# A change to a kernel

A Trainium2 kernel in raw Bass. Each change is traced through the code before it is run; then its result is given, and at the end why.

## The inputs

From the reference program:

~~~python
D_MODEL = 1024
BATCH = 1
SEQ = 256
DEPTH = 2
N_MIXERS = 2
N_SSD_LAYERS = (DEPTH + N_MIXERS - 1) // N_MIXERS
N_MLA_LAYERS = DEPTH // N_MIXERS
N_SUBLAYERS = 3
D_FF = 2816
FFN_RES_WEIGHT = 0.5
NORM_EPS = 1e-6
SSD_EXPAND = 2
D_INNER = SSD_EXPAND * D_MODEL
SSD_HEAD_DIM = 64
SSD_HEADS = D_INNER // SSD_HEAD_DIM
SSD_GROUPS = 8
SSD_HEADS_PER_GROUP = SSD_HEADS // SSD_GROUPS
SSD_STATE = 128
SSD_CONV = 5
SSD_CHUNK = 128
SSD_CONV_CH = D_INNER + 2 * SSD_GROUPS * SSD_STATE
SSD_IN = D_INNER + SSD_CONV_CH + 2 * SSD_HEADS
SSD_NORM_GROUP = D_INNER // SSD_GROUPS
MLA_HEADS = 16
MLA_Q_LORA = 384
MLA_KV_LORA = 256
MLA_NOPE = 64
MLA_ROPE = 32
MLA_V = 64
MLA_QK = MLA_NOPE + MLA_ROPE
MLA_IN = MLA_Q_LORA + MLA_KV_LORA + MLA_ROPE
ROPE_THETA = 10000.0
ATTN_Q_BLOCK = 128
MAX_POS_OFFSET = 1024
MIX_WIDTH = D_MODEL
RWKV_WIDTH = MIX_WIDTH // 2
HEAD_SIZE = 64
RWKV_HEADS = RWKV_WIDTH // HEAD_SIZE
DECAY_LORA = 64
AAA_LORA = 64
MV_LORA = 32
GATE_LORA = 128
def setup_inputs(seed=0):
    out = dict(first_inputs(seed))
    for name, value in second_inputs(seed + 1).items():
        if name != "x":
            out[name + "_2"] = value
    return out
def setup_inputs(seed=0):
    import zlib
    import numpy as np
    out = dict(_drawn_inputs(seed))
    spreads = {}
    factors = {'ssd_conv_b': 4.225,
     'ssd_d': 7.223,
     'mla_q_norm_g': 8.0,
     'mla_kv_norm_g': 4.238,
     'mla_q_head_g': 8.0,
     'mla_k_head_g': 8.0,
     'ada_b_2': 5.023,
     'ln1_g_2': 8.0,
     'w_up_2': 64.0,
     'a0_2': 6.565,
     'a_up_2': 7.354,
     'vres_down_2': 8.0,
     'vres_mu_2': 8.0,
     'vres_v0_2': 34.729,
     'vres_up_2': 8.0,
     'k_k_2': 64.0,
     'k_a_2': 8.0,
     'r_k_2': 7.165,
     'lnx_g_2': 64.0,
     'lnx_b_2': 64.0,
     'pool_scale_2': 64.0,
     'ln2_g_2': 64.0,
     'lnf_g_2': 31.035,
     'w0_2': 8.0,
     'peer_q_2': 4.028,
     'peer_keys_2': 4.54,
     'peer_u_2': 4.454,
     'peer_v_2': 3.638}
    for name, (base, spread) in spreads.items():
        noise = np.random.default_rng([zlib.crc32(name.encode()), seed]).standard_normal(out[name].shape)
        drawn = base * np.exp(spread * noise) if base else spread * noise
        out[name] = jnp.asarray(drawn.astype(out[name].dtype))
    for name, factor in factors.items():
        out[name] = (out[name] * factor).astype(out[name].dtype)
    return out
~~~

## The kernel

This version passes the check below. Parts that the changes do not touch are left out, as marked.

~~~python
from contextlib import ExitStack
import numpy as np
import concourse.bass as bass
from concourse import mybir
F32 = mybir.dt.float32
F32R = mybir.dt.float32r
BF16 = mybir.dt.bfloat16
I32 = mybir.dt.int32
U32 = mybir.dt.uint32
ALU = mybir.AluOpType
ACT = mybir.ActivationFunctionType
AX = mybir.AxisListType
P = 128
D = 1024
T = 256
DT = D // P
TT = T // P
FF = 2816
FT = FF // P
EPS = 1e-6
SSD_HEADS, SSD_GROUPS, DIN = 32, 8, 2048
ZT, XBCT = DIN // P, 4096 // P
CONV = 5
MH, NOPE, ROPE, QK, MV = 16, 64, 32, 96, 64
# ... lines 25 to 27 left out
CH = 64
# ... lines 29 to 32 left out
PH, NK, TOPK = 8, 128, 16
NSUB = 10
RING = 4
MORE = 8
STEP = 8
WS = 4
MOD_GROUPS = {0: (1, 2), 2: (3, 4), 3: (5, 6), 5: (7, 8, 9)}
MOD_RING = 4
NEG = -1e30
def stream_plan():
    base, n = {}, 0
    def add(name, count):
        nonlocal n
        base[name] = n
# ... lines 47 to 57 left out
    for l in range(2):
        add(("mix_in", l), 18 + l)
        add(("mix_out", l), DT)
        add(("peer_q", l), 2 * PH)
# ... lines 62 to 74 stand in the diff
        before.append(last[s])
        last[s] = n
    return slot, held, before
SLOT, HELD, BEFORE = ring_plan()
def ssd_order():
    xbc, z = iter(range(XBCT)), iter(range(ZT))
    order = [("dt", 0)]
    for _ in range(4):
# ... lines 83 to 85 left out
    return order, [p for p, (kind, _) in enumerate(order) if kind == "xbc"]
SSD_ORDER, SSD_X = ssd_order()
def split_plan():
    order = [BASE["ffn", f] + k for f in range(4) for k in range(3 * FT)]
# ... lines 90 to 97 left out
IN_PARTS = (0, 1, 2, 3, 5, 6, 7, 8, 9)
# ... lines 99 to 111 left out
def w_groups(n):
    if not FIRST_W <= n < LAST_W:
        return range(0)
# ... lines 115 to 121 stand in the diff
    for name, k in [
        ("c", 8), ("c_2", 8), ("norm_g", 48), ("b_mod", 144), ("ada_b", 96), ("ln1", 16), ("ln2", 16), ("lnf", 8),
# ... lines 124 to 161 left out
def build(nc, stream, mods, cols_d, consts_d, x_d, pos_d, wuq_d, wukv_d, keys_d, pool_d, lora_d, gup_d, vup_d, acts_d, out_d):
    with ExitStack() as ctx:
        def sb(name, shape, dt=F32):
            return ctx.enter_context(nc.sbuf_tensor(name, shape, dt))
        sem = {n: ctx.enter_context(nc.semaphore(n)) for n in SIGNALS}
# ... lines 167 to 174 left out
        with nc.sbuf_tensor("arena", [P, 128, 256], F32) as AR:
# ... lines 176 to 180 left out
        h, (h_lo,) = sb_twice("h", [P, DT, T], [([P, DT, T], F32R)])
        hh, (h_hi,) = sb_twice("hh", [P, DT, T], [([P, DT, T], F32R)])
# ... lines 183 to 185 left out
        ident, ones, iota, half = (kept[:, i * P:(i + 1) * P] for i in range(4))
# ... lines 187 to 189 left out
        modc = sb("modc", [P, NSUB, 24])
        omk = sb("one_minus_k_a", [P, 8])
        work, (_, gat_lo) = sb_twice("work", [P, 2048], [([P, 1024], F32), ([P, 4, T], F32R)])
        small, (gat_hi, _) = sb_twice("small", [P, 5, T], [([P, 4, T], F32R), ([P, T], F32)])
        ijg, rs, rv = small[:, 0:3, :], small[:, 3, :], small[:, 4, :]
        PS = ctx.enter_context(nc.psum_tensor("psum", [P, 8, 512], F32))
# ... lines 196 to 208 left out
        def col(name, k=0, n=1):
            return cols[:, COLS[name] + k:COLS[name] + k + n]
# ... lines 211 to 219 left out
        EV, n_ev = {}, 0
        for name, count in (("ssd_in", len(SSD_ORDER)), ("mla_in", 6), (("mix_in", 0), 18),
                            (("peer_q", 0), 16), (("mix_in", 1), 19), (("peer_q", 1), 16)):
            EV[name] = n_ev
            n_ev += count
        PRIME = 4
        MODSUM = AR[:, 66:102, :].rearrange("p a b -> p (a b)").rearrange("p (n k) -> p n k", n=9)
        MODRING = [AR[:, a:a + 4, :].rearrange("p a b -> p (a b)") for a in (22, 26, 106, 110)]
# ... lines 228 to 233 left out
        EXB = words(16, 25).rearrange("p (a b) -> p a b", a=3)
# ... lines 235 to 240 left out
        DT0, DT1, GN_T = (AR[:, 120 + i, :] for i in range(3))
# ... lines 242 to 247 stand in the diff
        WUKV = AR[:, 50:66, :].rearrange("p a b -> p (a b)").rearrange("p (k n) -> p k n", k=2)
# ... lines 249 to 257 left out
        STAT = AR[:, 30, :]
# ... lines 259 to 264 left out
        at = 0
# ... lines 266 to 292 left out
        QP = AR[:, 0:16, :]
# ... lines 294 to 307 left out
        def _(sp):
# ... lines 309 to 323 left out
                    sp.wait_ge(sem["block_used"], BEFORE[n] + 1)
# ... lines 325 to 333 left out
            sp.wait_ge(sem["out_ready"], DT)
# ... lines 335 to 337 left out
        def _(pe):
# ... lines 339 to 355 stand in the diff
                    mm = pe.matmul(PS[:, 2, 0:T], ones, SQ[:, d, :], start=(d == 0), stop=(d == DT - 1))
                mm.then_inc(sem["norm_sum"], 1)
            def h_in(s):
                pe.wait_ge(sem["h_ready"], 8 * s + 8)
            def open_acc():
                for b in range(4):
                    pe.matmul(PS[:, 4 + b, :], zeros[:, :], rep(zeros[:, :], 4), start=True, stop=False, skip_group_check=True)
            def parts(n, i=0):
# ... lines 364 to 376 stand in the diff
                        mm = pe.matmul(acc[:, d, :], lhs[:, d, :], rhs, start=False, stop=False, skip_group_check=True)
# ... lines 378 to 390 stand in the diff
                    pe.wait_ge(sem["gate_lo"], GATES["ffn", f] + j + 1)
                    rows_in_parts(w, wl, gat_hi[:, j % 2, :], gat_lo[:, j % 4, :])
            def project(first, count, ev, width=P, rows=0):
                if ev + PRIME > 0:
                    pe.wait_ge(sem["proj_evac"], ev + PRIME)
                def one(k, i):
                    w = arrived(first + k, i)
                    pe.wait_ge(sem["proj_evac"], i * 8 + (ev + k - 1 + PRIME))
# ... lines 399 to 401 left out
                    mm.then_inc(sem["block_used"], 1)
# ... lines 403 to 408 left out
            def out_project(first, rhs, ktiles=8):
                for d in range(DT):
                    for b in range(ktiles // 8):
# ... lines 412 to 415 left out
                        mm.then_inc(sem["block_used"], 1)
            def ssd():
                b0, ev, last = BASE["ssd_in"], EV["ssd_in"] + PRIME, len(SSD_ORDER)
                def turn_x(q):
                    pe.wait_ge(sem["conv_silu"], 16 + 4 * q + 4)
                    for tt in range(TT):
                        pe.wait_ge(sem["ssd_xtok"], 1 if q == 0 else 2 * q + tt)
# ... lines 423 to 435 stand in the diff
                            mm = pe.transpose(PS[:, 4, tt * 64:(tt + 1) * 64], DT0[0:64, tt * P:(tt + 1) * P], ident[0:64, 0:64])
# ... lines 437 to 445 left out
                        mm.then_inc(sem["ssd_cb"], 1)
# ... lines 447 to 456 stand in the diff
                    elif hd == 2:
                        pe.wait_ge(sem["proj_evac"], ev + last)
                    for k, (rows, to) in enumerate(((hd, slice(0, T)), (32 + hd, slice(T, 2 * T)))):
                        pe.matmul(PS[:, bank(hd), to], OHB[:, rows:rows + 1].to_broadcast([P, P]), SFR,
                                  start=k == 0, stop=False, skip_group_check=True)
                    pe.matmul(PS[:, bank(hd), 0:P], IDB[:, :], CMB[:, 0:P], start=False, stop=False, skip_group_check=True)
                    pe.matmul(PS[:, bank(hd), 3 * P:4 * P], IDB[:, :], CMB[:, P:2 * P], start=False, stop=False, skip_group_check=True)\
                        .then_inc(sem["ssd_seg"], 1)
# ... lines 465 to 467 left out
                        .then_inc(sem["ssd_seg"], 1)
                def outputs(hd):
# ... lines 470 to 473 left out
                    o, m, at = PS[r:r + 64, 6 + pair % 2, :], MB[:, hd % 2, :], slice(hd * 64, (hd + 1) * 64)
# ... lines 475 to 485 left out
                arguments(0)
# ... lines 487 to 498 stand in the diff
                squares(SSD_GROUPS - 1).then_inc(sem["ssd_ysum"], 1)
                pe.wait_ge(sem["ssd_inv"], 1)
                for g in range(SSD_GROUPS):
                    q, a = g // 2, g % 2
                    r = slice(32 * q, 32 * q + 32)
                    pe.matmul(PS[:, q, a * T:(a + 1) * T], ident[r, 32 * q + a:32 * q + a + 1].to_broadcast([32, P]), rs[r, :],
                              start=True, stop=True, skip_group_check=True).then_inc(sem["ssd_bc"], 1)
                first = [parts(BASE["ssd_out"] + d) for d in range(3)]
                for k in range(8):
                    pe.wait_ge(sem["ssd_ylo"], k + 1)
                    for d, (w, wl) in enumerate(first):
                        for j, (lhs, rhs) in enumerate(((w, YHI), (w, YLO), (wl, YHI))):
                            mm = pe.matmul(acc[:, d, :], lhs[:, k, :], rhs[:, k, :], start=d % 2 == 0 and k == 0 and j == 0, stop=False,
                                           skip_group_check=True)
                        if k == 7:
                            mm.then_inc(sem["block_used"], 1)
# ... lines 515 to 523 left out
                        mm.then_inc(sem["block_used"], 1)
            def mla():
# ... lines 526 to 529 left out
                pe.wait_ge(sem["proj_evac"], EV["mla_in"] + 5 + PRIME)
                for d in range(DT):
                    mm = pe.matmul(PS[64:96, 1, 0:T], w[:, d, 0:ROPE], h[:, d, :], start=(d == 0), stop=(d == DT - 1))
                mm.then_inc(sem["block_used"], 1)
# ... lines 534 to 611 left out
# ... lines 612 to 622 stand in the diff
# ... lines 623 to 657 left out
                pe.wait_ge(sem["proj_evac"], EV["mix_in", l] + 16 + L + PRIME)
# ... lines 659 to 797 left out
            def turned(bank, src):
                for m in range(4):
                    mm = pe.transpose(PS[:, bank, m * P:(m + 1) * P], src(m), ident)
# ... lines 801 to 810 stand in the diff
# ... lines 811 to 841 left out
                with pe.Fori(0, NK // 4) as i:
                    for k in range(4):
                        w, wl = parts(v0 + k, i)
# ... lines 845 to 858 stand in the diff
                for s, stage in ((3 * i, lambda: ffn(3 * i, 2 * i)), (3 * i + 1, ssd if i == 0 else mla),
                                 (3 * i + 2, lambda: ffn(3 * i + 2, 2 * i + 1))):
# ... lines 861 to 868 left out
        def _(act):
            chain = [0]
            def link(ins):
                chain[0] += 1
                ins.then_inc(sem["act_chain"], 1)
                act.wait_ge(sem["act_chain"], chain[0])
            def ready(n, i=0):
                act.wait_ge(sem["block_used"], i * STEP + (n + 1))
# ... lines 877 to 884 left out
            def shift(s):
                for d in range(DT):
                    act.wait_ge(sem["norm_scaled"], 8 * s + d + 1)
                    to = h_hi if s in IN_PARTS else h
                    act.activation(to[:, d, :], h[:, d, :], ACT.Identity, bias=modc[:, s, d:d + 1], scale=1.0)\
                       .then_inc(sem["h_ready"], 1)
            def split_hi(n, i=0):
                act.wait_ge(slot_full[SLOT[n]], i * 16 + HELD[n] * 16)
                if LAST_OF_SLOT[n] is not None:
                    act.wait_ge(sem["block_used"], i * 4 + (LAST_OF_SLOT[n] + 1))
# ... lines 895 to 902 stand in the diff
                    act.activation(sil[:, k % 4, :], PS[:, k % 2, 0:T], ACT.Silu).then_inc(sem["ffn_silu"], 1)
                    split_hi(base + 2 * k + 5)
                def gate_hi(j):
                    act.wait_ge(sem["ffn_a"], FT * f + j + 1)
                    act.activation(gat_hi[:, j % 2, :], ATF[:, j, :], ACT.Copy).then_inc(sem["gate_hi"], 1)
                gate_hi(0)
                gate_hi(1)
                for j in range(FT - 2):
                    ready(base + 2 * FT + j)
                    gate_hi(j + 2)
                    if j + 4 + 2 * FT < 3 * FT:
# ... lines 914 to 921 stand in the diff
                    act.activation(XBC[:, j, :], CVA[:, xi % 4, :], ACT.Silu, bias=col("conv_b", j), scale=1.0)\
                       .then_inc(sem["conv_silu"], 1)
                def x_out(q):
                    for tt in range(TT):
                        i = 2 * q + tt
                        act.wait_ge(sem["ssd_tr"], 2 + i)
                        act.activation(XTOK[:, tt, 512 * q:512 * (q + 1)], PS[:, 4 + tt, :], ACT.Copy).then_inc(sem["ssd_xtok"], 1)
                for p, (kind, k) in enumerate(SSD_ORDER):
                    ready(b0 + p)
                    bank = PS[:, p % 4, 0:T]
# ... lines 932 to 935 left out
                        act.activation(Z[:, k, :], bank, ACT.Silu).then_inc(sem["proj_evac"], 1)
# ... lines 937 to 945 left out
                        act.wait_ge(sem["proj_evac"], EV["ssd_in"] + 1 + PRIME)
# ... lines 947 to 967 left out
# ... lines 968 to 983 stand in the diff
                main(0)
                for hd in range(SSD_HEADS):
# ... lines 986 to 990 left out
                act.activation(rs, PS[:, 0, 0:T], ACT.Sqrt, bias=eps[:, 0:1], scale=1.0 / 256).then_inc(sem["ssd_rs"], 1)
                act.activation(rv, PS[:, 0, 0:T], ACT.Identity, bias=eps[:, 0:1], scale=1.0 / 256).then_inc(sem["ssd_rs"], 1)
# ... lines 993 to 999 left out
            def mla():
# ... lines 1001 to 1004 left out
                       .then_inc(sem["proj_evac"], 1)
                ready(b0 + 5)
                act.activation(KPE[64:96, :], PS[64:96, 1, 0:T], ACT.Copy).then_inc(sem["proj_evac"], 1)
                act.wait_ge(sem["proj_evac"], EV["mla_in"] + 6 + PRIME)
# ... lines 1009 to 1040 left out
                for n in range(MH + 1):
                    if n < MH:
# ... lines 1043 to 1045 left out
                        for q in range(TT):
                            e = act.activation(PROB[:, n % 2, q, :], PS[:, n % 2, q * T:(q + 1) * T], ACT.Exp,
                                               bias=STAT[:, 8 * n + 2 + q:8 * n + 3 + q], scale=QK ** -0.5,
                                               accum_out=STAT[:, 8 * n + 4 + q:8 * n + 5 + q])
                        e.then_inc(sem["mla_exp"], 1)
                    if n >= 1:
# ... lines 1052 to 1054 left out
                        act.activation(flat(PT[:, (n - 1) % 2, :, :]), PS[:, 2 + (n - 1) % 2, :], ACT.Copy)\
# ... lines 1056 to 1063 stand in the diff
                        e = act.activation(out[:, m, :], src[:, m, :], func, scale=col(name, 4 * l + m))
                    return e
                def evac_turned(bank, to):
# ... lines 1067 to 1073 stand in the diff
                        if p >= 4:
                            act.wait_ge(sem["rw_shift"], shifted + p - 3)
                        act.activation(ZPAD[:, p % 4, 1:1 + T], bank, ACT.Copy).then_inc(sem["proj_evac"], 1)
# ... lines 1077 to 1082 left out
                    elif p == L + 3:
                        act.wait_ge(sem["rw_lora"], 3 * l + 1)
                        for m in range(4):
                            e = act.activation(LD[:, m, :], PS[:, 2 + m // 2, (m % 2) * T:(m % 2 + 1) * T], ACT.Sigmoid,
                                               bias=col("w0", 4 * l + m), scale=1.0)
# ... lines 1088 to 1169 left out
                act.activation(flat(YR[:, 0:2, :]), PS[:, 2, :], ACT.Copy).then_inc(sem["rw_act"], 1)
# ... lines 1171 to 1173 left out
                act.wait_ge(sem["rw_dve"], dve_step("gnvar", l))
# ... lines 1175 to 1185 stand in the diff
                    o = SC[:, n // 4, 4 * (n % 4):4 * (n % 4) + 4, :]
                    act.activation(flat(o), PS[:, 4 + n % 4, :], ACT.Copy).then_inc(sem["pe_scev"], 1)
# ... lines 1188 to 1209 left out
                    act.wait_ge(sem["block_used"], i * 4 + (v0 + k - 3))
# ... lines 1211 to 1218 left out
            act.sem_inc(sem["proj_evac"], PRIME)
            act.wait_ge(sem["inits"], 4)
# ... lines 1221 to 1227 stand in the diff
                elif s == 1:
# ... lines 1229 to 1237 left out
        def _(dve):
            chain = [0]
            def link(ins):
                chain[0] += 1
                ins.then_inc(sem["dve_chain"], 1)
                dve.wait_ge(sem["dve_chain"], chain[0])
            def ready(n):
                dve.wait_ge(sem["block_used"], n + 1)
# ... lines 1246 to 1256 left out
            def first_products():
                dve.wait_ge(sem["cond_ready"], 1)
                for n in range(24):
# ... lines 1260 to 1262 left out
                    if d == 0:
                        ins = dve.tensor_scalar(out, w, cond[:, 0:1], None, ALU.mult)
                    else:
                        dve.wait_ge(sem["block_used"], n)
                        ins = dve.scalar_tensor_tensor(out, w, cond[:, d:d + 1], out, ALU.mult, ALU.add)
                    ins.then_inc(sem["block_used"], 1)
            def mod_products(f, m):
                t, d = divmod(m, 8)
                n = 24 * (MOD_GROUPS[f][0] - 1) + m
                c, slot, out = cond[:, (0 if MOD_GROUPS[f][t // 3] < 6 else 8) + d:][:, 0:1], MODRING[n % MOD_RING], MODSUM[:, t, :]
                dve.wait_ge(mod_full[n % MOD_RING], (n // MOD_RING + 1) * 16)
                if d == 0:
                    ins = dve.tensor_scalar(out, slot, c, None, ALU.mult)
                else:
# ... lines 1277 to 1302 stand in the diff
                       .then_inc(sem["x_upd"], 1)
            def split_lo(n, i=0):
                dve.wait_ge(sem["block_hi"], i * 4 + (NTH[n] + 1))
                dve.tensor_tensor(low(n), raw(n), whi[:, NTH[n] % WS, :].bitcast(F32), ALU.subtract)\
                   .then_inc(sem["block_lo"], 1)
            def rest_of_h(s):
                for d in range(DT):
                    dve.wait_ge(sem["h_ready"], 8 * s + d + 1)
                    dve.scalar_tensor_tensor(h_lo[:, d, :], h[:, d, :], modc[:, s, d:d + 1], h_hi[:, d, :].bitcast(F32), ALU.add,
                                             ALU.subtract).then_inc(sem["h_lo"], 1)
# ... lines 1313 to 1335 stand in the diff
                       .then_inc(sem["gate_lo"], 1)
                gate_lo(0)
                gate_lo(1)
                for j in range(FT - 2):
                    gate_lo(j + 2)
                    if j + 4 + 2 * FT < 3 * FT:
                        split_lo(base + 2 * FT + j + 4)
                    products(2 * FT + j)
# ... lines 1344 to 1352 stand in the diff
                    for k, j in enumerate((0, 1, 3, 4)):
                        if k:
                            dve.wait_ge(sem["conv_step"], 4 * xi + k)
                        to, at = (slice(2 - j, T), slice(0, T - 2 + j)) if j < 2 else (slice(0, T + 2 - j), slice(j - 2, T))
                        dve.scalar_tensor_tensor(o[:, to], src[:, at], col("conv_w", CONV * tile + j), o[:, to], ALU.mult, ALU.add)\
                           .then_inc(sem["conv_step"], 1)
                for p, (kind, k) in enumerate(SSD_ORDER):
# ... lines 1360 to 1365 stand in the diff
                    elif p == 8:
# ... lines 1367 to 1397 left out
                    dve.wait_ge(sem["ssd_exp"], hd + 1)
# ... lines 1399 to 1424 left out
            def mla():
# ... lines 1426 to 1493 left out
                        dve.tensor_copy(OT[:, p, :], PS[:, 4 + p % 2, 0:T]).then_inc(sem["mla_oev"], 1)
# ... lines 1495 to 1503 stand in the diff
                    n = order[p]
                    if not 14 <= n < 18:
# ... lines 1506 to 1510 left out
                        dve.wait_ge(sem["proj_evac"], EV["mix_in", l] + p + 1 + PRIME)
                        link(dve.tensor_tensor(dif, z[:, 0:T], z[:, 1:1 + T], ALU.subtract))
# ... lines 1513 to 1518 stand in the diff
                        for m in range(2 * (p - L - 4), 2 * (p - L - 4) + 2):
# ... lines 1520 to 1630 left out
# ... lines 1631 to 1638 stand in the diff
                done, spent = [3], [0.0]
# ... lines 1640 to 1740 left out
                        dve.wait_ge(sem["block_used"], i * 4 + (v0 + k - 3))
# ... lines 1742 to 1763 left out
# ... lines 1764 to 1775 stand in the diff
# ... lines 1776 to 1784 left out
        def _(pool):
            chain = [0]
            def link(ins):
                chain[0] += 1
                ins.then_inc(sem["pool_chain"], 1)
                pool.wait_ge(sem["pool_chain"], chain[0])
# ... lines 1791 to 1800 left out
                        pool.wait_ge(sem["mod_acc"], i * MOD_RING + (first + slot + 1))
# ... lines 1802 to 1810 left out
            pool.wait_ge(sem["h_ready"], 16)
# ... lines 1812 to 1821 left out
            pool.wait_ge(sem["proj_evac"], EV["mla_in"] + 6 + PRIME)
# ... lines 1823 to 1852 left out
                pool.wait_ge(sem["proj_evac"], EV["mix_in", l] + 16 + L + PRIME)
# ... lines 1854 to 1862 left out
                pool.wait_ge(sem["proj_evac"], EV["mix_in", l] + 16 + L + PRIME)
# ... lines 1864 to 1901 left out
    before, upto = i[:, None] < i[None, :], i[:, None] <= i[None, :]
# ... lines 1903 to 1939 left out
    first = {"z": 0, "xbc": ZT, "dt": ZT + XBCT}
# ... lines 1941 to 1957 left out
    parts = {
        "c": _columns(a["c"], 8), "c_2": _columns(a["c_2"], 8), "norm_g": _columns(a["norm_g"], 48),
        "b_mod": _columns(a["b_mod"], 144), "ada_b": _columns(a["ada_b_2"], 96), "ln1": _columns(a["ln1_g_2"], 16),
        "ln2": _columns(a["ln2_g_2"], 16), "lnf": _columns(a["lnf_g_2"], 8), "dt_bias": _square(np.tile(a["ssd_dt_bias"].reshape(-1), 2)),
        "a_log": _square(np.tile(a["ssd_a_log"].reshape(-1), 2)),
        "conv_w": a["ssd_conv_w"][0].reshape(CONV, XBCT, P).transpose(2, 1, 0).reshape(P, XBCT * CONV),
# ... lines 1964 to 1992 left out
~~~

## The check

Each version is built for the chip and then run in the instruction-level simulator with its race detector on. The run must end, and the outputs must be finite and agree with the reference within bounds. A version can fail by a data race, a semaphore race, a deadlock, NaN or inf, wrong values, a read of memory that it has not written, or a refusal by the build. The simulator fills memory that was never written with NaN and refuses most reads of bytes that still belong to an earlier tile.

## Change 1, to the kernel above

~~~diff
--- before.py
+++ after.py
@@ -62,13 +62,18 @@
         add(("uv", l), 2 * NK)
     return base, n
 BASE, NBLOCKS = stream_plan()
+WIDE, SSD_CYCLE = range(RING + MORE), (*range(RING), *range(RING + MORE - 4, RING + MORE))
+CYCLES = {0: (0, range(RING)), BASE["ffn", 0]: (4, WIDE), BASE["ssd_in"]: (0, SSD_CYCLE), BASE["ssd_out"]: (1, range(RING)),
+          BASE["ffn", 1]: (1, WIDE), BASE["ffn", 2]: (0, WIDE), BASE["mla_in"]: (3, range(RING)), BASE["ffn", 3]: (1, WIDE),
+          BASE["mix_in", 0]: (0, range(RING))}
 def ring_plan():
-    wide = {BASE["ffn", f] + k for f in range(4) for k in range(3 * FT)}
-    starts = {BASE["ffn", f] for f in range(4)} | {BASE["ffn", f] + 3 * FT for f in range(4)}
-    slot, held, before, count, last, at = [], [], [], [0] * (RING + MORE), [None] * (RING + MORE), 0
+    count, last = [0] * (RING + MORE), [None] * (RING + MORE)
+    slot, held, before, at, cycle = [], [], [], 0, range(RING)
     for n in range(NBLOCKS):
-        at = 0 if n in starts else at + (n > 0)
-        s = (at + RING) % (RING + MORE) if n in wide else at % RING
+        at += 1
+        if n in CYCLES:
+            at, cycle = CYCLES[n]
+        s = cycle[at % len(cycle)]
         count[s] += 1
         slot.append(s)
         held.append(count[s])
@@ -115,7 +120,13 @@
     of = LAST_W - FIRST_W
     return range((n - FIRST_W) * (T // 4) // of, (n - FIRST_W + 1) * (T // 4) // of)
 UV = {BASE["uv", l] + m: (l, m) for l in range(2) for m in range(2 * NK)}
-ARENA_FREE = {BASE["ffn", f]: 8 * s for f, s in enumerate((0, 2, 3, 5)) if s}
+ARENA_FREE = {BASE["ffn", f] + RING - 1: 8 * s for f, s in ((1, 2), (3, 5))}
+FIRST = {0: BASE["ffn", 0], 1: BASE["ssd_in"], 2: BASE["ffn", 1], 3: BASE["ffn", 2], 5: BASE["ffn", 3], 6: BASE["mix_in", 0],
+         7: BASE["peer_q", 0], 8: BASE["mix_in", 1], 9: BASE["peer_q", 1]}
+EARLY = (1, 3, 6)
+MOD_NOW, MOD_LATER = {0: 1, 1: 3, 3: 5}, {0: 2, 1: 4, 3: 6, 4: 7, 6: 8}
+def mod_groups(s):
+    return (0,) if s == 0 else MOD_GROUPS.get(s - 1, ())
 COLS = {}
 def _cols():
     n = 0
@@ -242,6 +253,7 @@
         HOT, PAIR = AR[:, 127, 0:64], AR[:, 127, 64:128]
         MB = flat(h[:, 0:6, :]).rearrange("p (a b) -> p a b", a=2)
         SFR, OHB = gat_lo[:, 0, :], gat_lo[:, 1, 0:64]
+        ARG_BANKS = (4, 5, 3, 1)
         IDB = ctx.enter_context(nc.sbuf_tensor("ident_bf16", [P, P], BF16))
         QLAT, KVLAT, KPE = AR[:, 24:27, :], AR[:, 27:29, :], AR[:, 29, :]
         WUQ = AR[:, 32:50, :].rearrange("p a b -> p (a b)").rearrange("p (k n) -> p k n", k=3)
@@ -339,17 +351,32 @@
             def arrived(n, i=0):
                 pe.wait_ge(slot_full[SLOT[n]], i * (STEP // RING * 16) + HELD[n] * 16)
                 return raw(n).rearrange("p (k c) -> p k c", k=8)
-            def mod_columns(s, j):
+            def mod_sums(s, j, part):
+                for m in part:
+                    mm = pe.matmul(PS[:, 7, j * 24 + m:j * 24 + m + 1], MODSUM[:, 3 * j + m // 8, m % 8 * P:(m % 8 + 1) * P],
+                                   ones[:, 0:1], start=True, stop=True)
+                return mm
+            def mod_now(s):
+                if s not in MOD_NOW:
+                    return
                 if s == 0:
                     pe.wait_ge(sem["block_used"], 24)
                 else:
                     pe.wait_ge(sem["mod_acc"], 24 * s)
+                mod_sums(s, 0, range(16)).then_inc(sem["mod_sum"], 1)
+            def mod_later(s):
+                if s not in MOD_LATER:
+                    return
+                groups = mod_groups(s)
+                pe.wait_ge(sem["mod_cols"], MOD_LATER[s] - 1)
                 if s:
-                    pe.wait_ge(sem["mod_cols"], s)
-                for m in range(24):
-                    mm = pe.matmul(PS[:, 3, j * 24 + m:j * 24 + m + 1], MODSUM[:, 3 * j + m // 8, m % 8 * P:(m % 8 + 1) * P],
-                                   ones[:, 0:1], start=True, stop=True)
+                    pe.wait_ge(sem["mod_acc"], 24 * groups[-1])
+                for j, g in enumerate(groups):
+                    mm = mod_sums(s, j, range(16 if g == s else 0, 24))
                 mm.then_inc(sem["mod_sum"], 1)
+            def mod_read(s):
+                if s in MOD_LATER:
+                    pe.wait_ge(sem["mod_cols"], MOD_LATER[s])
             def norm_sum(s):
                 for d in range(DT):
                     pe.wait_ge(sem["norm_sq"], 8 * s + d + 1)
@@ -364,13 +391,32 @@
                 pe.wait_ge(sem["block_lo"], i * 4 + (NTH[n] + 1))
                 return (whi[:, NTH[n] % WS, :].rearrange("p (k c) -> p k c", k=8),
                         low(n).rearrange("p (k c) -> p k c", k=8))
-            def columns_in_parts(out, w, wl, h_at=None):
+            def columns_in_parts(out, w, wl):
                 for d in range(DT):
-                    if h_at is not None:
-                        pe.wait_ge(sem["h_lo"], h_at + d + 1)
                     for p, (lhs, rhs) in enumerate(((w, h_hi), (w, h_lo), (wl, h_hi))):
                         mm = pe.matmul(out, lhs[:, d, :], rhs[:, d, :], start=(d == 0 and p == 0), stop=(d == DT - 1 and p == 2))
                 mm.then_inc(sem["block_used"], 1)
+            def front(s, outs):
+                at = 8 * IN_PARTS.index(s)
+                blocks = [(parts(FIRST[s] + n), out, opens) for n, (out, opens) in enumerate(outs[0:2])]
+                last = FIRST[s] + 2, *outs[2]
+                def rounded(w, wl, out, opens, d):
+                    pe.matmul(out, w[:, d, :], h_hi[:, d, :], start=opens and d == 0, stop=False, skip_group_check=True)
+                    pe.matmul(out, wl[:, d, :], h_hi[:, d, :], start=False, stop=False, skip_group_check=True)
+                for d in range(DT):
+                    pe.wait_ge(sem["h_ready"], 8 * s + d + 1)
+                    for (w, wl), out, opens in blocks:
+                        rounded(w, wl, out, opens, d)
+                third = parts(last[0])
+                for d in range(DT):
+                    rounded(*third, last[1], last[2], d)
+                for k, ((w, _), out, _) in enumerate(blocks + [(third, *last[1:])]):
+                    for d in range(DT):
+                        if k == 0:
+                            pe.wait_ge(sem["h_lo"], at + d + 1)
+                        mm = pe.matmul(out, w[:, d, :], h_lo[:, d, :], start=False, stop=d == DT - 1, skip_group_check=True)
+                    mm.then_inc(sem["block_used"], 1)
+                mod_later(s)
             def rows_in_parts(w, wl, hi, lo):
                 for d in range(DT):
                     for lhs, rhs in ((w, hi), (w, lo), (wl, hi)):
@@ -378,13 +424,14 @@
                 mm.then_inc(sem["block_used"], 1)
             def ffn(s, f):
                 base = BASE["ffn", f]
-                for k in range(FT):
+                front(s, ((PS[:, 0, 0:T], True), (PS[:, 0, T:2 * T], False), (PS[:, 1, 0:T], True)))
+                for k in range(1, FT):
                     if k >= 2:
                         pe.wait_ge(sem["ffn_a"], FT * f + k - 1)
-                    for half_ in range(2):
+                    for half_ in range(1 if k == 1 else 0, 2):
                         w, wl = parts(base + 2 * k + half_)
-                        columns_in_parts(PS[:, k % 2, half_ * T:(half_ + 1) * T], w, wl,
-                                         8 * IN_PARTS.index(s) if k == half_ == 0 else None)
+                        columns_in_parts(PS[:, k % 2, half_ * T:(half_ + 1) * T], w, wl)
+                mod_read(s)
                 open_acc()
                 for j in range(FT):
                     w, wl = parts(base + 2 * FT + j)
@@ -423,13 +470,16 @@
                         for j in range(4):
                             mm = pe.transpose(PS[:, 4 + tt, j * P:(j + 1) * P], XS[:, 4 * q + j, tt * P:(tt + 1) * P], ident)
                         mm.then_inc(sem["ssd_tr"], 1)
-                for p in range(last):
+                front(1, [(PS[:, p, 0:T], True) for p in range(3)])
+                for p in range(3, last):
                     w, wl = parts(b0 + p)
                     if p >= 4:
                         pe.wait_ge(sem["proj_evac"], ev + p - 3)
                         if p - 4 in SSD_X:
                             pe.wait_ge(sem["conv_step"], 4 * SSD_X.index(p - 4) + 4)
-                    columns_in_parts(PS[:, p % 4, 0:T], w, wl, 8 * IN_PARTS.index(1) if p == 0 else None)
+                    columns_in_parts(PS[:, p % 4, 0:T], w, wl)
+                    if p == 6:
+                        mod_read(1)
                     if p == 20:
                         pe.wait_ge(sem["ssd_dt"], 1)
                         for tt in range(TT):
@@ -447,10 +497,10 @@
                     if p in (31, 36, 42, 47):
                         turn_x((31, 36, 42, 47).index(p))
                 def bank(hd):
-                    return (4, 5, 3)[hd % 3]
+                    return ARG_BANKS[hd % 4]
                 def arguments(hd):
-                    if hd >= 3:
-                        pe.wait_ge(sem["ssd_exp"], hd - 2)
+                    if hd >= 4:
+                        pe.wait_ge(sem["ssd_exp"], hd - 3)
                     elif hd == 0:
                         pe.wait_ge(sem["ssd_f"], 2)
                         pe.wait_ge(sem["ssd_xtok"], 9)
@@ -487,12 +537,13 @@
                 arguments(1)
                 limits(0)
                 arguments(2)
+                arguments(3)
                 for hd in range(SSD_HEADS):
                     if hd + 1 < SSD_HEADS:
                         limits(hd + 1)
                     outputs(hd)
-                    if hd + 3 < SSD_HEADS:
-                        arguments(hd + 3)
+                    if hd + 4 < SSD_HEADS:
+                        arguments(hd + 4)
                     if hd >= 8 and hd % 4 == 0:
                         squares(hd // 4 - 2)
                 squares(SSD_GROUPS - 2)
@@ -612,11 +663,13 @@
                 out_project(BASE["mla_out"], lambda k: OT[:, k, :])
             def rwkv(l):
                 first, L = BASE["mix_in", l], 2 + l
-                for p in range(16 + L):
+                front(6 + 2 * l, [(PS[:, bank, 0:T], True) for bank in (0, 1, 6)])
+                for p in range(3, 16 + L):
                     w, wl = parts(first + p)
                     pe.wait_ge(sem["proj_evac"], EV["mix_in", l] + p - 1 + PRIME)
-                    columns_in_parts(PS[:, p % 2, 0:T], w, wl, 8 * IN_PARTS.index(6 + 2 * l) if p == 0 else None)
+                    columns_in_parts(PS[:, p % 2, 0:T], w, wl)
                     if p == L + 2:
+                        mod_read(6 + 2 * l)
                         pe.wait_ge(sem["rw_w"], 64 + 80 * l)
                         pe.wait_ge(sem["rw_act"], act_step("lo", l))
                         for k, (lhs, rhs) in enumerate(((WUP[0:64, :], LO[0:64, :]), (WUP[64:128, :], LO[64:128, :]), (GUP, GD))):
@@ -801,10 +854,12 @@
                 mm.then_inc(sem["rw_tr"], 1)
             def peer(l):
                 q0, u0, v0 = BASE["peer_q", l], BASE["uv", l], BASE["uv", l] + NK
-                for n in range(2 * PH):
+                front(7 + 2 * l, [(PS[:, n, 0:T], True) for n in range(3)])
+                for n in range(3, 2 * PH):
                     w, wl = parts(q0 + n)
-                    pe.wait_ge(sem["proj_evac"], EV["peer_q", l] + n - 1 + PRIME)
-                    columns_in_parts(PS[:, n % 2, 0:T], w, wl, 8 * IN_PARTS.index(7 + 2 * l) if n == 0 else None)
+                    if n >= 4:
+                        pe.wait_ge(sem["proj_evac"], EV["peer_q", l] + n - 3 + PRIME)
+                    columns_in_parts(PS[:, n % 4, 0:T], w, wl)
                 pe.wait_ge(sem["proj_evac"], EV["peer_q", l] + 16 + PRIME)
                 pe.wait_ge(sem["pe_keys"], 16 * (l + 1))
                 for tt in range(TT):
@@ -845,14 +900,11 @@
                         pe.wait_ge(sem["gate_lo"], i * 4 + (GATES["uv", l] + k + 1))
                         rows_in_parts(w, wl, gat_hi[:, k, :], gat_lo[:, k, :])
             def begin(s):
-                group = (0,) if s == 0 else MOD_GROUPS.get(s - 1, ())
-                if group:
-                    mod_columns(group[0], 0)
                 norm_sum(s)
-                for j in range(1, len(group)):
-                    mod_columns(group[j], j)
-                if len(group) > 1:
-                    pe.wait_ge(sem["mod_cols"], group[-1] + 1)
+                mod_now(s)
+                if s not in IN_PARTS:
+                    mod_later(s)
+                    mod_read(s)
             pe.wait_ge(sem["inits"], 4)
             pe.wait_ge(sem["loads"], 48)
             for i in range(2):
@@ -895,8 +947,7 @@
                 act.activation(whi[:, NTH[n] % WS, :], raw(n), ACT.Copy).then_inc(sem["block_hi"], 1)
             def ffn(f):
                 base = BASE["ffn", f]
-                for n in range(4):
-                    split_hi(base + n)
+                split_hi(base + 3)
                 for k in range(FT):
                     split_hi(base + 2 * k + 4)
                     act.wait_ge(sem["block_used"], base + 2 * k + 2)
@@ -914,8 +965,7 @@
                         split_hi(base + 2 * FT + j + 4)
             def ssd():
                 b0, o0, last = BASE["ssd_in"], BASE["ssd_out"], len(SSD_ORDER)
-                for p in range(4):
-                    split_hi(b0 + p)
+                split_hi(b0 + 3)
                 def conv_out(xi):
                     j = SSD_ORDER[SSD_X[xi]][1]
                     act.wait_ge(sem["conv_step"], 4 * xi + 4)
@@ -968,16 +1018,16 @@
                     if p in (32, 37, 43, 48):
                         x_out((32, 37, 43, 48).index(p))
                 def both(hd):
-                    return PS[:, (4, 5, 3)[hd % 3], 0:T], PS[:, (4, 5, 3)[hd % 3], T:2 * T], EXB[:, hd % 3, :]
+                    return PS[:, ARG_BANKS[hd % 4], 0:T], PS[:, ARG_BANKS[hd % 4], T:2 * T], EXB[:, hd % 3, :]
                 def main(hd):
-                    act.wait_ge(sem["ssd_seg"], hd + 1 if hd < 2 else 2 * hd)
+                    act.wait_ge(sem["ssd_seg"], hd + 1 if hd < 2 else hd + 2 if hd < 4 else 2 * hd - 1)
                     if hd >= 3:
                         act.wait_ge(sem["ssd_m"], hd - 2)
                     f, b, e = both(hd)
                     act.activation(e[:, 0:T], f, ACT.Exp, bias=NST[:, 0, hd:hd + 1], scale=1.0)
                     act.activation(e[:, T:2 * T], b, ACT.Exp, bias=NST[:, 1, 32 + hd:33 + hd], scale=1.0).then_inc(sem["ssd_main"], 1)
                 def other(hd):
-                    act.wait_ge(sem["ssd_seg"], min(2 * hd + 3, 2 * SSD_HEADS))
+                    act.wait_ge(sem["ssd_seg"], 3 if hd == 0 else min(2 * hd + 4, hd + SSD_HEADS + 1))
                     f, b, e = both(hd)
                     act.activation(e[:, 512:640], b[:, 0:P], ACT.Exp, bias=NST[:, 0, 32 + hd:33 + hd], scale=1.0)
                     act.activation(e[:, 640:768], f[:, P:T], ACT.Exp, bias=NST[:, 1, hd:hd + 1], scale=1.0).then_inc(sem["ssd_exp"], 1)
@@ -1056,8 +1106,7 @@
                            .then_inc(sem["mla_pts"], 1)
             def rwkv(l):
                 first, shifted, L, order = BASE["mix_in", l], 14 * l, 2 + l, mix_order(l)
-                for p in range(4):
-                    split_hi(first + p)
+                split_hi(first + 3)
                 act.wait_ge(sem["rw_zpad"], l + 1)
                 def by_column(out, src, name, func=ACT.Copy):
                     for m in range(4):
@@ -1067,7 +1116,7 @@
                     act.activation(to, PS[:, bank, :], ACT.Copy).then_inc(sem["rw_trev"], 1)
                 for p in range(16 + L):
                     ready(first + p)
-                    n, bank = order[p], PS[:, p % 2, 0:T]
+                    n, bank = order[p], PS[:, 6 if p == 2 else p % 2, 0:T]
                     if 14 <= n < 18:
                         act.activation(PL[:, n - 14, :], bank, ACT.Copy).then_inc(sem["proj_evac"], 1)
                     else:
@@ -1175,11 +1224,10 @@
                 act.activation(rs, rv, ACT.Sqrt).then_inc(sem["rw_act"], 1)
             def peer(l):
                 q0, u0, v0 = BASE["peer_q", l], BASE["uv", l], BASE["uv", l] + NK
-                for n in range(4):
-                    split_hi(q0 + n)
+                split_hi(q0 + 3)
                 for n in range(2 * PH):
                     ready(q0 + n)
-                    act.activation(QP[:, n, :], PS[:, n % 2, 0:T], ACT.Copy).then_inc(sem["proj_evac"], 1)
+                    act.activation(QP[:, n, :], PS[:, n % 4, 0:T], ACT.Copy).then_inc(sem["proj_evac"], 1)
                     split_hi(q0 + n + 4 if n + 4 < 2 * PH else u0 + n + 4 - 2 * PH)
                 for n in range(8):
                     act.wait_ge(sem["pe_sc"], 8 * l + n + 1)
@@ -1221,7 +1269,13 @@
             act.wait_ge(sem["loads"], 48)
             act.activation(cond[:, :], cols[:, 0:16], ACT.Silu).then_inc(sem["cond_ready"], 1)
             for s in range(NSUB):
+                if s and s in IN_PARTS:
+                    for p in range(3 if s in EARLY else 2):
+                        split_hi(FIRST[s] + p)
                 norm_squares(s)
+                if s in IN_PARTS and s not in EARLY:
+                    for p in range(2 if s else 0, 3):
+                        split_hi(FIRST[s] + p)
                 shift(s)
                 if s in (0, 2, 3, 5):
                     ffn((0, 2, 3, 5).index(s))
@@ -1277,26 +1331,57 @@
                     dve.wait_ge(sem["mod_acc"], n)
                     ins = dve.scalar_tensor_tensor(out, slot, c, out, ALU.mult, ALU.add)
                 ins.then_inc(sem["mod_acc"], 1)
-            def mod_columns(s, j):
-                dve.wait_ge(sem["mod_sum"], s + 1)
-                bias = col("b_mod", 24 * s, 24) if s < 6 else col("ada_b", 24 * (s - 6), 24)
+            def mod_bias(s, a, b):
+                return col("b_mod", 24 * s + a, b - a) if s < 6 else col("ada_b", 24 * (s - 6) + a, b - a)
+            def mod_scale(s):
                 g = col("norm_g", 8 * s, 8) if s < 6 else col("ln1" if s % 2 == 0 else "ln2", 8 * ((s - 6) // 2), 8)
-                m = modc[:, s, :]
-                dve.tensor_tensor(m, PS[:, 3, 24 * j:24 * j + 24], bias, ALU.add).then_inc(sem["mod_cols"], 1)
-                dve.wait_ge(sem["mod_cols"], s + 1)
-                link(dve.scalar_tensor_tensor(m[:, 8:16], m[:, 8:16], 1.0, g, ALU.add, ALU.mult))
+                link(dve.scalar_tensor_tensor(modc[:, s, 8:16], modc[:, s, 8:16], 1.0, g, ALU.add, ALU.mult))
+            def mod_gate(s):
                 if s in (0, 2, 3, 5):
-                    link(dve.tensor_scalar(m[:, 16:24], m[:, 16:24], 0.5, None, ALU.mult))
+                    link(dve.tensor_scalar(modc[:, s, 16:24], modc[:, s, 16:24], 0.5, None, ALU.mult))
+            def mod_now(s):
+                if s not in MOD_NOW:
+                    return
+                dve.wait_ge(sem["mod_sum"], MOD_NOW[s])
+                dve.tensor_tensor(modc[:, s, 0:16], PS[:, 7, 0:16], mod_bias(s, 0, 16), ALU.add).then_inc(sem["mod_cols"], 1)
+                dve.wait_ge(sem["mod_cols"], MOD_NOW[s])
+                mod_scale(s)
+            def mod_later(s):
+                if s not in MOD_LATER:
+                    return
+                dve.wait_ge(sem["mod_sum"], MOD_LATER[s])
+                for j, g in enumerate(mod_groups(s)):
+                    a = 16 if g == s else 0
+                    ins = dve.tensor_tensor(modc[:, g, a:24], PS[:, 7, 24 * j + a:24 * j + 24], mod_bias(g, a, 24), ALU.add)
+                ins.then_inc(sem["mod_cols"], 1)
+                dve.wait_ge(sem["mod_cols"], MOD_LATER[s])
+                for g in mod_groups(s):
+                    if g != s:
+                        mod_scale(g)
+                    mod_gate(g)
             def normed(s):
+                if s in EARLY:
+                    split_lo(FIRST[s] + 2)
                 dve.wait_ge(sem["norm_sqrt"], 2 * s + 1)
                 link(dve.reciprocal(rs[:, :], rs[:, :]))
                 dve.wait_ge(sem["norm_sqrt"], 2 * s + 2)
                 refine(rs[:, :], rv[:, :], SQ[:, 0, :])
+                mod_now(s)
                 for d in range(DT):
                     g = modc[:, s, 8 + d:9 + d] if s < NSUB else col("lnf", d)
                     dve.scalar_tensor_tensor(h[:, d, :], x[:, d, :], g, rs[:, :], ALU.mult, ALU.mult)\
                        .then_inc(sem["norm_scaled" if s < NSUB else "out_ready"], 1)
+                if s in IN_PARTS:
+                    if s and s not in EARLY:
+                        split_lo(FIRST[s] + 2)
+                    rest_of_h(s)
+                    split_lo(FIRST[s] + 3)
+                elif s < NSUB:
+                    mod_later(s)
             def residual(s, last):
+                if s + 1 in FIRST:
+                    for p in range(2):
+                        split_lo(FIRST[s + 1] + p)
                 for d in range(DT):
                     ready(last(d | 1))
                     dve.scalar_tensor_tensor(x[:, d, :], acc[:, d, :], modc[:, s, 16 + d:17 + d], x[:, d, :], ALU.mult, ALU.add)\
@@ -1313,23 +1398,24 @@
             def ffn(f):
                 base = BASE["ffn", f]
                 s = (0, 2, 3, 5)[f]
-                rest_of_h(s)
                 ahead = [0]
                 def products(block):
                     total = 24 * len(MOD_GROUPS[s])
                     for m in range(ahead[0], min(total, (block + 1) * total // (3 * FT - 8))):
                         mod_products(s, m)
                         ahead[0] = m + 1
-                for n in range(4):
-                    split_lo(base + n)
                 for k in range(FT):
                     split_lo(base + 2 * k + 4)
-                    products(2 * k)
+                    if k == 1:
+                        mod_later(s)
+                    if k:
+                        products(2 * k)
                     dve.wait_ge(sem["ffn_silu"], FT * f + k + 1)
                     dve.wait_ge(sem["block_used"], base + 2 * k + 2)
                     dve.tensor_tensor(ATF[:, k, :], sil[:, k % 4, :], PS[:, k % 2, T:2 * T], ALU.mult).then_inc(sem["ffn_a"], 1)
                     split_lo(base + 2 * k + 5)
-                    products(2 * k + 1)
+                    if k:
+                        products(2 * k + 1)
                 def gate_lo(j):
                     dve.wait_ge(sem["gate_hi"], GATES["ffn", f] + j + 1)
                     dve.tensor_tensor(gat_lo[:, j % 4, :], ATF[:, j, :], gat_hi[:, j % 2, :].bitcast(F32), ALU.subtract)\
@@ -1344,9 +1430,6 @@
                 residual(s, lambda d: base + 3 * FT - 1)
             def ssd():
                 b0, o0, last = BASE["ssd_in"], BASE["ssd_out"], len(SSD_ORDER)
-                rest_of_h(1)
-                for p in range(4):
-                    split_lo(b0 + p)
                 def conv(p, xi, tile):
                     o, src = CVA[:, xi % 4, :], PS[:, p % 4, 0:T]
                     dve.wait_ge(sem["proj_evac"], EV["ssd_in"] + p + 1 + PRIME)
@@ -1360,6 +1443,8 @@
                     if kind == "xbc":
                         conv(p, SSD_X.index(p), k)
                     split_lo(b0 + p + 4 if p + 4 < last else o0 + p + 4 - last)
+                    if p == 2:
+                        mod_later(1)
                     if p == 4:
                         dve.wait_ge(sem["ssd_abs"], 1)
                         dve.tensor_scalar(SF, AUX, 1.0, None, ALU.add).then_inc(sem["ssd_w"], 1)
@@ -1495,9 +1580,6 @@
                 residual(4, lambda d: BASE["mla_out"] + d)
             def rwkv(l):
                 first, shifted, L, order = BASE["mix_in", l], 14 * l, 2 + l, mix_order(l)
-                rest_of_h(6 + 2 * l)
-                for p in range(4):
-                    split_lo(first + p)
                 def m8(v):
                     return v.rearrange("p m (t c) -> p (m t) c", t=TT)
                 for p in range(16 + L):
@@ -1513,6 +1595,8 @@
                         dve.scalar_tensor_tensor(o, dif, mu, z[:, 1:1 + T], ALU.mult, ALU.add).then_inc(sem["rw_shift"], 1)
                     if p + 4 < 16 + L:
                         split_lo(first + p + 4)
+                    if p == 2:
+                        mod_later(6 + 2 * l)
                     if p in (L + 4, L + 5):
                         dve.wait_ge(sem["rw_w"], 64 + 80 * l)
                         dve.wait_ge(sem["rw_act"], act_step("ld", l))
@@ -1631,8 +1715,7 @@
                 residual(6 + 2 * l, lambda d: BASE["mix_out", l] + d)
             def peer(l):
                 q0, u0, v0 = BASE["peer_q", l], BASE["uv", l], BASE["uv", l] + NK
-                rest_of_h(7 + 2 * l)
-                for n in range(2 * PH):
+                for n in range(4, 2 * PH):
                     split_lo(q0 + n)
                 for n in range(3):
                     split_lo(u0 + n)
@@ -1764,12 +1847,10 @@
             link(dve.tensor_scalar(omk[:, :], col("k_a", 0, 8), -1.0, 1.0, ALU.mult, ALU.add))
             first_products()
             for s in range(NSUB):
-                group = (0,) if s == 0 else MOD_GROUPS.get(s - 1, ())
-                if group:
-                    mod_columns(group[0], 0)
+                if s == 0:
+                    for p in range(3):
+                        split_lo(FIRST[0] + p)
                 normed(s)
-                for j in range(1, len(group)):
-                    mod_columns(group[j], j)
                 if s in (0, 2, 3, 5):
                     ffn((0, 2, 3, 5).index(s))
                 elif s == 1:
~~~

### Trace

1. Hunks in order.
   - `ring_plan`: slots come from `CYCLES`; ssd_in cycles slots 0-3 and 8-11.
   - `ARENA_FREE`: now at blocks ffn1+3 and ffn3+3; new `FIRST`, `EARLY`, `MOD_NOW`, `MOD_LATER`, `mod_groups`.
   - `ARG_BANKS` (4, 5, 3, 1) in ssd, with new `ssd_seg` counts.
   - PE: modulation sums move from bank 3 to bank 7, split into now and later; `front` interleaves three blocks for ffn, ssd, rwkv and peer.
   - rwkv p=2 uses bank 6; peer uses `n % 4`.
   - ACT and DVE: first splits move before or around the norm; `rest_of_h` moves into `normed`; `mod_now`/`mod_later` on DVE.

2. Slots. ffn0 starts at 4 and has 66 blocks: at runs 4..69, ending in slot 9. ssd_in has 49 blocks, at 0..48, ending in slot 0. ssd_out starts at 1 over four slots; with 16 blocks it ends at 16, slot 0. ffn1 takes 1, 2, 3, then slot 4 at ffn1+3, exactly where `BASE["ffn", f] + RING - 1` waits. It ends at 66, slot 6; ffn2 goes 0..65. mla_in goes 3..8 and mla_out 9..16; ffn3 again reaches slot 4 at its fourth block. mix_in0 restarts at 0, as the old plan did after an ffn, so the uv alignment is unchanged. ffn2 follows ffn1 with no arena user between, so its dropped wait has no client. Reuse remains guarded by `sp.wait_ge(sem["block_used"], BEFORE[n] + 1)`. The addresses of slots 8-11 against ssd buffers are left out.

3. Early splits: can they deadlock? DVE in `residual(1)` splits ffn1+0 and ffn1+1 before `ready(last(d | 1))`. ACT splits those two before `norm_squares(2)`, which is the step that needs the residual. Their ring slots 1 and 2 were last used by ssd_out blocks 12 and 13, and the `whi` ring reaches back four split blocks. PE finishes those without waiting for the residual, so the chain ends. The third comes after `norm_squares` on ACT and after the scaling on DVE for s=2. For s=1, an `EARLY` stage, ACT splits three before the squares and DVE takes the third before the square root. At s=0 ACT runs the squares, then splits 0..2, while DVE waits for them; PE's `norm_sum(0)` needs only `norm_sq`. Block +3 is split by ACT after `shift` and by DVE after `rest_of_h`, whose inputs are already posted. For s=3 no residual split happens, since 4 is not in `FIRST`, and residual(9) has no successor.

4. `front` for ffn. Block 0 goes to bank 0 columns 0:T with start at d=0; block 1 goes to T:2T without start, second in issue order. The Trainium skill's PSUM page says a start clears the bits of the whole bank and that a matmul without it overwrites where the bit is clear, so block 1 begins fresh. No second start touches bank 0 before both finish. `block_used` rises for blocks 0, 1, 2 in that order. ACT's silu waits for `base + 2 * k + 2`, hence both halves.

5. Is bank 2 still being read as the norm sum when the third block writes it in ssd or peer? The third block comes after all eight `h_ready` waits, and shift follows the scaling that needed both square-root reads. Bank 6 in rwkv is an accumulator bank; the same waits follow the residual's reads. p=3 uses bank 1 after `p - 1` = 2 evacuations, which covers p=1. ACT reads 6 for p == 2, matching PE.

6. Modulation counts. PE and DVE increments run: s=0 gives 1, 2; s=1 gives 3, 4; s=3 gives 5, 6; s=4 gives 7; s=6 gives 8. Both dictionaries agree. Groups are (0), (1,2), (3,4), (5,6), (7,8,9); `mod_acc` waits are 24 and 48, 72 and 96, 144, 216. Own-stage scale and shift come in `mod_now`; later groups are scaled by `if g != s`. Gates precede their residuals.

7. Bank 7 overlap. `mod_now` follows `norm_sum`, whose eight waits follow the accumulator reads. `mod_later` waits for `MOD_LATER[s] - 1`, so DVE has read the first columns. Before reuse, ffn has `mod_read` ahead of `open_acc`, ssd at p=6, rwkv at p=L+2. DVE reaches its `mod_later(1)` at p=2 after split b0+6, which PE's p=6 needs anyway; no cycle. In ffn, DVE's k=1 needs split base+6, freed by block base+2 inside `front`.

8. MODSUM reuse. In ffn at stages 0 and 3 `products` begins only at k=1 after `mod_later`, so DVE has waited for `mod_sum`; at stages 2 and 5 it has waited already in `mod_later(1)` and `mod_later(4)`. In ssd and rwkv the sums now run after blocks 0..2 are published, so evacuations of p=0..2 may overlap the reading of AR rows 66..101. Those destinations' addresses are left out; this stays an open risk.

9. ssd arguments. Issue is a0, a1, l0, a2, a3, l1, a4, l2: counts 1, 2, 3, 4, 5, 6, 7, 8. `main` waits 1, 2, 4, 5, then 2hd-1 (a4=7, a31=61). `other` waits 3, then l1=6, l28=60, l29=62, l30=63, l31=64; the `min` gives all of these. Bank reuse for hd waits `ssd_exp` hd-3, which is other(hd-4). Bank 1 at hd=3 follows hd=2's wait for all `proj_evac`, and turn_x(3) waited for `conv_silu` 32, so DVE's conv reads are over. A reader of bank 1 in the left-out lines cannot be excluded.

10. Peer. n=4 waits for EV+1, the evacuation of n=0; n=15 waits for 12, that of n=11, the same bank 3. ACT reads `n % 4`. DVE starts at 4 because 0, 1 came in the residual and 2, 3 in `normed`. `rest_of_h` precedes `split_lo(FIRST[s] + 3)`, and PE waits `h_lo` only after the high products, so neither blocks the other.

11. Weighing. No printed count or wait fails. The riskiest new access is the late MODSUM read at stages 1 and 6; for bank 7 itself, `pe.wait_ge(sem["mod_cols"], MOD_LATER[s])` closes it. What remains rests on unseen arena addresses, where a race would be the likely form. The forecast is a pass.

Verdict before the run: it passes the check (chance of passing: 70 in 100).

### Result

The version passed the check. It also gave the right result on a Trainium2 chip.

## Why change 1 passed

A near version read memory that it had not written, or went out of bounds:

~~~text
RuntimeError: Attempt to read data for sbuf tensor modc (id: 24) accessed memory that's uninitialized
~~~

From that version to this one:

~~~diff
--- before.py
+++ after.py
@@ -125,5 +125,5 @@
          7: BASE["peer_q", 0], 8: BASE["mix_in", 1], 9: BASE["peer_q", 1]}
 EARLY = (1, 3, 6)
-WITH_MOD = (0, 1, 3, 4, 6)
+MOD_NOW, MOD_LATER = {0: 1, 1: 3, 3: 5}, {0: 2, 1: 4, 3: 6, 4: 7, 6: 8}
 def mod_groups(s):
     return (0,) if s == 0 else MOD_GROUPS.get(s - 1, ())
@@ -358,5 +358,5 @@
                 return mm
             def mod_now(s):
-                if s not in WITH_MOD:
+                if s not in MOD_NOW:
                     return
                 if s == 0:
@@ -366,17 +366,16 @@
                 mod_sums(s, 0, range(16)).then_inc(sem["mod_sum"], 1)
             def mod_later(s):
-                if s not in WITH_MOD:
+                if s not in MOD_LATER:
                     return
-                k, groups = WITH_MOD.index(s), mod_groups(s)
-                pe.wait_ge(sem["mod_cols"], 2 * k + 1)
+                groups = mod_groups(s)
+                pe.wait_ge(sem["mod_cols"], MOD_LATER[s] - 1)
                 if s:
                     pe.wait_ge(sem["mod_acc"], 24 * groups[-1])
-                mm = mod_sums(s, 0, range(16, 24))
-                for j in range(1, len(groups)):
-                    mm = mod_sums(s, j, range(24))
+                for j, g in enumerate(groups):
+                    mm = mod_sums(s, j, range(16 if g == s else 0, 24))
                 mm.then_inc(sem["mod_sum"], 1)
             def mod_read(s):
-                if s in WITH_MOD:
-                    pe.wait_ge(sem["mod_cols"], 2 * WITH_MOD.index(s) + 2)
+                if s in MOD_LATER:
+                    pe.wait_ge(sem["mod_cols"], MOD_LATER[s])
             def norm_sum(s):
                 for d in range(DT):
@@ -1342,24 +1341,22 @@
                     link(dve.tensor_scalar(modc[:, s, 16:24], modc[:, s, 16:24], 0.5, None, ALU.mult))
             def mod_now(s):
-                if s not in WITH_MOD:
+                if s not in MOD_NOW:
                     return
-                k = WITH_MOD.index(s)
-                dve.wait_ge(sem["mod_sum"], 2 * k + 1)
+                dve.wait_ge(sem["mod_sum"], MOD_NOW[s])
                 dve.tensor_tensor(modc[:, s, 0:16], PS[:, 7, 0:16], mod_bias(s, 0, 16), ALU.add).then_inc(sem["mod_cols"], 1)
-                dve.wait_ge(sem["mod_cols"], 2 * k + 1)
+                dve.wait_ge(sem["mod_cols"], MOD_NOW[s])
                 mod_scale(s)
             def mod_later(s):
-                if s not in WITH_MOD:
+                if s not in MOD_LATER:
                     return
-                k, groups = WITH_MOD.index(s), mod_groups(s)
-                dve.wait_ge(sem["mod_sum"], 2 * k + 2)
-                ins = dve.tensor_tensor(modc[:, s, 16:24], PS[:, 7, 16:24], mod_bias(s, 16, 24), ALU.add)
-                for j, g in enumerate(groups[1:]):
-                    ins = dve.tensor_tensor(modc[:, g, :], PS[:, 7, 24 * j + 24:24 * j + 48], mod_bias(g, 0, 24), ALU.add)
+                dve.wait_ge(sem["mod_sum"], MOD_LATER[s])
+                for j, g in enumerate(mod_groups(s)):
+                    a = 16 if g == s else 0
+                    ins = dve.tensor_tensor(modc[:, g, a:24], PS[:, 7, 24 * j + a:24 * j + 24], mod_bias(g, a, 24), ALU.add)
                 ins.then_inc(sem["mod_cols"], 1)
-                dve.wait_ge(sem["mod_cols"], 2 * k + 2)
-                mod_gate(s)
-                for g in groups[1:]:
-                    mod_scale(g)
+                dve.wait_ge(sem["mod_cols"], MOD_LATER[s])
+                for g in mod_groups(s):
+                    if g != s:
+                        mod_scale(g)
                     mod_gate(g)
             def normed(s):
~~~

The weak point is that each `modc` row must be written before it is read. `MOD_GROUPS` gives `mod_groups(s)` as (0), (1, 2), (3, 4), (5, 6), (7, 8, 9) at stages 0, 1, 3, 4, 6. Only at 0, 1 and 3 is the first group the stage itself; at 4 and 6 it is 5 and 7.

The near version treated all five alike. At stage 4 its `mod_now` and `modc[:, s, 16:24]` wrote row 4 again, which `mod_later(3)` had already filled, and `groups[1:]` wrote only row 6. Row 5 was never written. The simulator's message names `modc` without a column; the first such read is likely the scale `modc[:, s, 8 + d:9 + d]` in `normed(5)`. Rows 4 and 6 would also have received another group's sums, which no message shows.

This version limits `MOD_NOW` to stages 0, 1 and 3, and `mod_later` writes every group under its own number: `a = 16 if g == s else 0`, with `if g != s` adding the scale. PE sums the matching columns with `range(16 if g == s else 0, 24)`. Rows 5 and 7 are thus complete before stages 5 and 7 read them. The rule that a read needs an earlier write comes from the check and the message; the mismatch comes from the code.

The trace in hindsight. Step 6 decided it: it lists the groups, quotes `if g != s` and counts both semaphores correctly. It did not ask whether every `modc` row is written before its first read, and step 11 ranked the MODSUM read as the main risk.

Step 6 is true where it says "Own-stage scale and shift come in `mod_now`", but it does not say that only stages 0, 1 and 3 have a group of their own. Rows 4 and 6 come from `mod_later(3)` and `mod_later(4)`, and rows 2, 5, 7, 8 and 9 also from `mod_later`.

The slot, `ssd_seg`, `mod_acc` and peer counts recompute. Steps 2, 8 and 9 left questions on left-out lines: the ring addresses, the evacuations beside MODSUM, and other readers of bank 1. The pass shows no race there in the simulator run; the chip run gave the right result.

To carry over. When a step that fills table rows is split into a part now and a part later, list for every stage which row each part writes, and check that a group's first member really is the current stage.
